# A change to a kernel

A Trainium2 kernel in Tile for eight cores. Each change is traced through the code before it is run; then its result is given, and at the end why.

## The inputs

From the reference program:

~~~python
D_MODEL = 1024
BATCH = 1
SEQ = 1024
DEPTH = 1
CTX_LEN = 256
GRID_W = 64
A_CHUNK = 2 * GRID_W
A_WIDTH = D_MODEL
A_GROUPS = 8
A_GROUP_DIM = A_WIDTH // A_GROUPS
GLA_HEADS = 4
GLA_DK = D_MODEL // 2
GLA_DV = D_MODEL
GLA_HEAD_K = GLA_DK // GLA_HEADS
GLA_HEAD_V = GLA_DV // GLA_HEADS
GLA_GATE_RANK = 16
GLA_TAU = 16.0
GLA_CHUNK = 64
N_EXPERTS = 16
N_EXPERT_GROUPS = 4
EXPERTS_PER_GROUP = N_EXPERTS // N_EXPERT_GROUPS
TOP_K = 2
D_EXPERT = 3 * D_MODEL // 2
MOE_BLOCK = 128
EPS = 1e-6
IN_SIZES = (2 * A_WIDTH, GLA_DK, GLA_DK, GLA_DV, GLA_DV, GLA_GATE_RANK, GLA_GATE_RANK, 2 * D_MODEL)
IN_COLS = sum(IN_SIZES)
kernel_name = "hybrid_gmlp_gla_moe_diffusion_block"
_drawn_inputs = setup_float32
def setup_float32(seed: int = 0) -> dict:
    key = jax.random.key(0)
    ks = iter(jax.random.split(key, 32))
    nrm = lambda shape, std: jax.random.normal(next(ks), shape, jnp.float32) * std
    L = DEPTH
    return {
        "x": nrm((BATCH, SEQ, D_MODEL), 1.0),
        "c": nrm((BATCH, D_MODEL), 1.0),
        "ctx": nrm((BATCH, CTX_LEN, D_MODEL), 1.0),
        "c_ctx": nrm((D_MODEL,), 1.0),
        "w_mod": nrm((L, D_MODEL, 6 * D_MODEL), 0.5 * D_MODEL ** -0.5),
        "b_mod": nrm((L, 6 * D_MODEL), 0.01),
        "g_norm1": 1.0 + nrm((L, D_MODEL), 0.01),
        "g_norm2": 1.0 + nrm((L, D_MODEL), 0.01),
        "w_in": nrm((L, D_MODEL, IN_COLS), D_MODEL ** -0.5),
        "w_gate2": nrm((L, 2, GLA_GATE_RANK, GLA_DK), GLA_GATE_RANK ** -0.5),
        "b_gate2": nrm((L, 2, GLA_DK), 0.1),
        "gla_norm_g": 1.0 + nrm((L, GLA_DV), 0.01),
        "sgu_ln_g": 1.0 + nrm((L, A_WIDTH), 0.01),
        "sgu_ln_b": nrm((L, A_WIDTH), 0.01),
        "sgu_w": nrm((L, A_GROUPS, A_CHUNK, A_CHUNK), A_CHUNK ** -0.5),
        "sgu_b": 1.0 + nrm((L, A_GROUPS, A_CHUNK), 0.01),
        "w_branch_a": nrm((L, A_WIDTH, D_MODEL), A_WIDTH ** -0.5),
        "w_branch_b": nrm((L, GLA_DV, D_MODEL), GLA_DV ** -0.5),
        "b_branch": nrm((L, 2 * D_MODEL), 0.01),
        "w_out": nrm((L, D_MODEL, D_MODEL), D_MODEL ** -0.5),
        "w_router": nrm((D_MODEL, N_EXPERTS), D_MODEL ** -0.5),
        "b_router": nrm((N_EXPERTS,), 0.01),
        "w_exp_gate": nrm((L, N_EXPERTS, D_MODEL, D_EXPERT), D_MODEL ** -0.5),
        "w_exp_up": nrm((L, N_EXPERTS, D_MODEL, D_EXPERT), D_MODEL ** -0.5),
        "w_exp_down": nrm((L, N_EXPERTS, D_EXPERT, D_MODEL), D_EXPERT ** -0.5),
        "g_final": 1.0 + nrm((D_MODEL,), 0.01),
    }
def setup_float32(seed=0):
    import zlib
    import numpy as np
    out = dict(_drawn_inputs(seed))
    spreads = {}
    factors = {'ctx': 3.81,
     'c_ctx': 5.384,
     'g_norm1': 5.775,
     'g_norm2': 18.203,
     'b_gate2': 4.632,
     'gla_norm_g': 99.708,
     'sgu_ln_g': 94.17,
     'sgu_ln_b': 92.332,
     'sgu_b': 64.0,
     'b_branch': 28.855,
     'b_router': 33.769,
     'g_final': 168.021}
    for name, (base, spread) in spreads.items():
        noise = np.random.default_rng([zlib.crc32(name.encode()), seed]).standard_normal(out[name].shape)
        drawn = base * np.exp(spread * noise) if base else spread * noise
        out[name] = __import__('jax').numpy.asarray(drawn.astype(out[name].dtype))
    for name, factor in factors.items():
        out[name] = (out[name] * factor).astype(out[name].dtype)
    return out
def setup_inputs():
    return {k: jnp.asarray(v).astype(jnp.bfloat16) for k, v in setup_float32(0).items()}
~~~

## The kernel

This version passes the check below. Parts that the changes do not touch are left out, as marked.

~~~python
import math
from concourse import mybir
import concourse.bass as bass
from concourse.kernels.custom_comms.mesh import (
    tile_mesh_allgather_device,
    tile_mesh_alltoall_device,
)
BF = mybir.dt.bfloat16
F32 = mybir.dt.float32
I32 = mybir.dt.int32
U32 = mybir.dt.uint32
ALU = mybir.AluOpType
ACTF = mybir.ActivationFunctionType
AXL = mybir.AxisListType
AX = ("core_a", "core_b", "hbm")
RG = [list(range(8))]
EPS = 1e-6
CAP = 192
OV = 64
K = 1024
def input_shard_spec():
    return {
        "x": (None, AX, None),
        "ctx": (None, AX, None),
        "gla_norm_g": (None, AX),
        "w_exp_gate": (None, AX, None, None),
        "w_exp_up": (None, AX, None, None),
        "w_exp_down": (None, AX, None, None),
    }
def kernel(tc, ins, outs):
    nc = tc.nc
    V, S, G, T, SY = nc.vector, nc.scalar, nc.gpsimd, nc.tensor, nc.sync
    sp = tc.sbuf_pool(name="small", bufs=1)
    bp = tc.sbuf_pool(name="big", bufs=1)
    pp = tc.psum_pool(name="ps", bufs=8)
    dp = tc.tile_pool(name="dram", bufs=1, space=bass.MemoryType.DRAM)
    with sp as sp, bp as bp, pp as pp, dp as dp:
        cnt = [0]
        def small(shape, dt=F32, name=None):
            cnt[0] += 1
            return sp.tile(shape, dt, name=name or f"sm{cnt[0]}")
        def big(shape, dt, off, name):
            return bp.tile(shape, dt, offset=int(off * K), name=name)
        def ps(shape, dt=F32):
            cnt[0] += 1
            return pp.tile(shape, dt, name=f"ps{cnt[0]}", tag="ps")
        def rsqrt(out, src, eps=EPS, steps=3):
            shp = [src.shape[0], src.shape[1]]
            v, t = small(shp), small(shp)
            V.tensor_scalar(v[:], src, eps, None, op0=ALU.add)
            yi = out.bitcast(I32)
            V.tensor_scalar(yi, v[:].bitcast(I32), 1, None, op0=ALU.logical_shift_right)
            V.tensor_scalar(yi, yi, -1.0, float(0x5F3759DF), op0=ALU.mult, op1=ALU.add)
            V.tensor_scalar(v[:], v[:], -0.5, None, op0=ALU.mult)
            for _ in range(steps):
                V.tensor_tensor(t[:], out, out, op=ALU.mult)
                V.tensor_tensor(t[:], t[:], v[:], op=ALU.mult)
                V.scalar_tensor_tensor(out, t[:], 1.5, out, op0=ALU.add, op1=ALU.mult)
        def ag(out, in_, stream=None):
            tile_mesh_allgather_device(tc, out, in_, "R p f -> S p R f", replica_groups=RG, stream=stream)
        def split(hi, lo, src):
            S.copy(hi, src)
            V.tensor_tensor(lo, src, hi, op=ALU.subtract)
        def acc(out, pairs, first=True, last=True):
            n = len(pairs)
            for i, (l, r) in enumerate(pairs):
                T.matmul(out, lhsT=l, rhs=r, start=(first and i == 0), stop=(last and i == n - 1))
        order_sp = tc.manual_schedule(engines={mybir.EngineType.SP})
        order_sp.__enter__()
        pid = SY.partition_id()
        hd = pid // 2
        warm = small([128, 3])
        V.memset(warm[:], 0.0)
        S.activation(warm[:, 2:3], warm[:, 2:3], ACTF.Exp)
        cvec = small([128, 2, 8], BF)
        SY.dma_start(out=cvec[:, 0], in_=ins["c"][0].rearrange("(p k) -> p k", k=8))
        SY.dma_start(out=cvec[:, 1], in_=ins["c_ctx"].rearrange("(p k) -> p k", k=8))
        rows = small([64, 128], BF)
        SY.dma_start(out=rows[24:30], in_=ins["b_mod"][0].rearrange("(s q) -> s q", q=1024)[:, bass.ds(pid * 128, 128)])
        S.dma_start(out=rows[0:8], in_=ins["g_norm1"][0].rearrange("(r p) -> r p", p=128))
        wmod = big([128, 6, 8, 128], BF, 118, "wmod")
        wm = ins["w_mod"][0].rearrange("(p k) f -> p k f", k=8)
        xt = big([128, 1024], BF, 130, "xt")
        ct = big([32, 1024], BF, 132, "ct")
        for m in (1, 0):
            SY.dma_start(out=wmod[:, m], in_=wm[:, :, bass.ds(pid * 128 + 1024 * m, 128)])
        S.dma_start(out=xt[:], in_=ins["x"][0])
        S.dma_start(out=ct[:], in_=ins["ctx"][0])
        S.dma_start(out=rows[8:16], in_=ins["g_norm2"][0].rearrange("(r p) -> r p", p=128))
        S.dma_start(out=rows[16:24], in_=ins["g_final"].rearrange("(r p) -> r p", p=128))
        S.dma_start(out=rows[32:33], in_=ins["gla_norm_g"][0].rearrange("(r p) -> r p", p=128))
        SY.dma_start(out=rows[30:31], in_=ins["b_branch"][:, bass.ds(pid * 128, 128)])
        SY.dma_start(out=rows[31:32], in_=ins["b_branch"][:, bass.ds(pid * 128 + 1024, 128)])
        SY.dma_start(out=rows[33:35], in_=ins["b_gate2"][0, :, bass.ds(hd * 128, 128)])
        wi = ins["w_in"][0].rearrange("(k p) f -> p k f", p=128)
        wlr = small([128, 8, 32], BF, "wlr")
        SY.dma_start(out=wlr[:], in_=wi[:, :, 5120:5152])
        winK = big([128, 8, 128], BF, 166, "winK")
        winVV = big([128, 2, 8, 128], BF, 168, "winVV")
        winQ = big([128, 8, 128], BF, 172, "winQ")
        winU = big([128, 8, 128], BF, 174, "winU")
        winB2 = big([128, 3, 8, 128], BF, 176, "winB2")
        def wcols(dst, c0):
            SY.dma_start(out=dst, in_=wi[:, :, bass.ds(c0, 128)])
        wcols(winK[:], hd * 128 + 2560)
        wcols(winVV[:, 0], pid * 128 + 3072)
        def load_mod2():
            for m in range(2, 6):
                SY.dma_start(out=wmod[:, m], in_=wm[:, :, bass.ds(pid * 128 + 1024 * m, 128)])
        wg2 = small([64, 2, 128], BF)
        V.memset(wg2[:], 0.0)
        for d in range(2):
            for a in range(2):
                SY.dma_start(out=wg2[32 * a + 16 * d : 32 * a + 16 * d + 16, d], in_=ins["w_gate2"][0, d, :, bass.ds(hd * 128, 128)])
        ones = small([128, 128], BF, "ones")
        G.memset(ones[:], 1.0)
        ident = small([128, 128], BF, "ident")
        G.affine_select(out=ident[:], in_=ones[:], pattern=[[1, 128]], compare_op=ALU.is_equal, fill=0.0, base=0, channel_multiplier=-1)
        ones_f = small([128, 128], F32, "ones_f")
        G.memset(ones_f[:], 1.0)
        ident_f = small([128, 128], F32, "ident_f")
        V.tensor_copy(ident_f[:], ident[:])
        mask = small([128, 2, 128], BF, "mask")
        G.affine_select(out=mask[:, 0], in_=ones[:], pattern=[[1, 128]], compare_op=ALU.is_ge, fill=0.0, base=0, channel_multiplier=-1)
        G.memset(mask[0:64, 0, 64:128], 0.0)
        G.affine_select(out=mask[:, 1], in_=ones[:], pattern=[[-1, 128]], compare_op=ALU.is_ge, fill=0.0, base=0, channel_multiplier=1)
        G.memset(mask[64:128, 1, 0:64], 0.0)
        tri = small([128, 128], BF, "tri")
        G.affine_select(out=tri[:], in_=ones[:], pattern=[[1, 128]], compare_op=ALU.is_ge, fill=0.0, base=-1, channel_multiplier=-1)
        o256 = small([128, 1], F32, "o256")
        G.memset(o256[:], 1.0 / 256)
        o1024 = small([128, 1], BF, "o1024")
        G.memset(o1024[:], 1.0 / 1024)
        iota = small([128, CAP], BF, "iota")
        G.iota(iota[:], pattern=[[1, CAP]], base=0, channel_multiplier=0, allow_small_or_imprecise_dtypes=True)
        rmask = big([128, 1280], BF, 160.5, "rmask")
        G.memset(rmask[:], 1.0)
        G.memset(rmask[:].rearrange("p (n c) -> p n c", c=64)[:, :, 0:1], 0.0)
        epsb = small([128, 1])
        G.memset(epsb[:], EPS)
        pcol = small([128, 1])
        G.iota(pcol[:], pattern=[[0, 1]], base=0, channel_multiplier=1, allow_small_or_imprecise_dtypes=True)
        rcol = small([128, 8])
        G.iota(rcol[:], pattern=[[1, 8]], base=0, channel_multiplier=0, allow_small_or_imprecise_dtypes=True)
        prc = small([128, 8, 2], BF, "prc")
        V.tensor_copy(prc[:, :, 0:1], pcol[:].unsqueeze(1).broadcast_to([128, 8, 1]))
        V.tensor_copy(prc[:, :, 1], rcol[:])
        io16u, eid = small([128, 16], U32), small([128, 2], U32)
        G.iota(io16u[:], pattern=[[1, 16]], base=0, channel_multiplier=0)
        V.tensor_copy(eid[:], io16u[:, bass.ds(V.partition_id() * 2, 2)])
        io16 = small([128, 16], F32)
        G.iota(io16[:], pattern=[[1, 16]], base=0, channel_multiplier=0, allow_small_or_imprecise_dtypes=True)
        thr = small([128, 16], F32)
        G.iota(thr[:], pattern=[[OV, 16]], base=0, channel_multiplier=0, allow_small_or_imprecise_dtypes=True)
        Mp = small([128, 15, 2], BF, "Mp")
        G.memset(Mp[:], 0.0)
        th = small([128, 2, 8])
        S.activation(th[:], cvec[:], ACTF.Exp, scale=-1.0)
        V.tensor_scalar(th[:], th[:], 1.0, None, op0=ALU.add)
        V.reciprocal(th[:], th[:])
        sc = small([128, 8, 4], BF, "sc")
        scv = sc[:].rearrange("p k c -> p c k")
        V.tensor_tensor(th[:], th[:], cvec[:], op=ALU.mult)
        V.tensor_copy(scv[:, 0:2], th[:])
        V.tensor_tensor(scv[:, 2:4], th[:], scv[:, 0:2], op=ALU.subtract)
        pv = ps([128, 64], BF)
        T.transpose(pv[:, :35], rows[0:35], ident[0:35, 0:35])
        vec = small([128, 35], F32, "vec")
        V.tensor_copy(vec[:], pv[:, :35])
        def modpart(m0, m1):
            n = m1 - m0
            pm = ps([128, n, 4])
            for m in range(m0, m1):
                for k in range(8):
                    T.matmul(pm[:, m - m0], lhsT=wmod[:, m, k], rhs=sc[:, k], start=(k == 0), stop=(k == 7))
            mine = small([128, n, 2], F32)
            V.tensor_tensor(mine[:], pm[:, :, 0:2], vec[:, 24 + m0 : 24 + m1].unsqueeze(2).broadcast_to([128, n, 2]), op=ALU.add)
            V.tensor_tensor(mine[:], mine[:], pm[:, :, 2:4], op=ALU.add)
            mv_ = small([128, 8, n, 2], F32)
            ag(mv_[:].rearrange("p r a b -> p r (a b)"), mine[:].rearrange("p a b -> p (a b)"))
            return mv_
        mod1 = modpart(0, 2)
        xT = small([128, 8, 128], BF, "xT")
        junk = big([128, 1024], F32, 134, "junk")
        ss = small([128, 2])
        V.memset(ss[:], 1024.0)
        own = ((xt, 128, 0), (ct, 32, 1))
        for (src, n, col) in own:
            S.activation(junk[:n], src[:], ACTF.Square, accum_out=ss[:n, col : col + 1])
        V.tensor_scalar(ss[:], ss[:], 1.0 / 1024, None, op0=ALU.mult)
        rr = small([128, 2])
        rsqrt(rr[:], ss[:])
        xr = []
        for (src, n, col) in own:
# ... lines 195 to 197 left out
            for k in range(8):
                T.transpose(pt[:, k], src[:, k * 128 : (k + 1) * 128], ident[:n, :n])
            xsb = xT if col == 0 else big([128, 8, n], BF, 139, "xTc")
            S.copy(xsb[:], pt[:])
            prb = ps([128, n])
# ... lines 203 to 206 left out
        A = small([128, 8, 2])
# ... lines 208 to 229 left out
        KA = [(k, a) for k in range(8) for a in range(2)]
# ... lines 231 to 239 left out
        C_U, C_R, C_GB, C_GA = winU, winB2[:, 0], winB2[:, 1], winB2[:, 2]
        wcols(winQ[:], hd * 128 + 2048)
        wcols(winVV[:, 1], pid * 128 + 1024)
        for i, base in enumerate((4096, 6176, 5152)):
            wcols(winB2[:, i], pid * 128 + base)
        wcols(winU[:], pid * 128)
        load_mod2()
        def wload(nm, off):
            w = big([128, 8, 1024], BF, off, nm)
            for j in range(4):
                SY.dma_start(
                    out=w[:, 2 * j : 2 * j + 2],
                    in_=ins[nm][0].rearrange("(k p) f -> p k f", p=128)[:, 2 * j : 2 * j + 2],
                )
            return w
        def eload(nm_, e, off):
            n = 12 if nm_ == "w_exp_down" else 8
            w = big([128, n, 12288 // n], BF, off, f"{nm_}{e}")
            src = ins[nm_][0, e].rearrange("(k p) f -> p k f", p=128)
            for j in range(0, n, 2):
                SY.dma_start(out=w[:, j : j + 2], in_=src[:, j : j + 2])
            return w
        sgw = big([128, 8, 128], BF, 163, "sgw")
        SY.dma_start(out=sgw[:], in_=ins["sgu_w"][0].rearrange("g t s -> t g s"))
# ... lines 264 to 276 left out
        def load_dn(e, i, off, n=4):
            w = big([128, n, 1024], BF, off, f"down{e}{i}")
            src = ins["w_exp_down"][0, e].rearrange("(k p) f -> p k f", p=128)
            for j in range(0, n, 2):
                SY.dma_start(out=w[:, j : j + 2], in_=src[:, 4 * i + j : 4 * i + j + 2])
            for j in range(n):
                dn[e, 4 * i + j] = w[:, j]
# ... lines 284 to 289 left out
        def half(a, h, k):
            return hT[a][:, 4 * h : 4 * h + 4, k]
        for a2 in range(2):
            V.tensor_copy(hTc[:, :, a2].rearrange("p k r t -> p r k t"), hcx[:, :, :, a2])
# ... lines 294 to 301 left out
        for a in range(2):
            for i, p in enumerate(pkq):
                pass
                acc(p[:], [((winK, winQ)[i // 2][:, k], half(a, i % 2, k)) for k in range(8)], first=(a == 0), last=(a == 1))
        for i, p in enumerate(pkq):
            if i < 2:
                S.copy(kT[:, 256 + 512 * i : 768 + 512 * i], p[:])
            else:
                V.tensor_copy(qT[:, 512 * (i - 2) : 512 * (i - 2) + 512], p[:])
        qb = small([128, 1], F32, "qb")
        V.memset(qb[:], -0.5 * math.log(128.0))
        a0 = big([128, 2, 1280], F32, 74, "a0")
        zm = big([128, 2, 1280], F32, 84, "zm")
        for d in range(2):
            bg = vec[:, 33 + d : 34 + d]
            for j, (t0, n) in enumerate(((0, 256), (256, 512), (768, 512))):
                p = ps([128, 512])
                rhs = lrA[:, :, 128:160] if j == 0 else lrA[:, 4 * j - 4 : 4 * j, 0:128]
                T.matmul(p[:, :n], lhsT=wg2[:, d], rhs=rhs, start=True, stop=True)
                S.activation(a0[:, d, t0 : t0 + n], p[:, :n], ACTF.Abs, bias=bg)
# ... lines 322 to 326 left out
        for d in range(2):
            V.tensor_tensor(zm[:, d], zm[:, d], a0[:, d], op=ALU.subtract)
            if d == 0:
                V.tensor_tensor_scan(b[:, d], rmask[:], zm[:, d], 0.0, op0=ALU.mult, op1=ALU.add)
            else:
                V.tensor_tensor_scan(b[:, d, ::-1], rmask[:], zm[:, d, ::-1], 0.0, op0=ALU.mult, op1=ALU.add)
        dl = small([128, 2, 20], F32, "dl")
# ... lines 334 to 336 left out
        for d in range(2):
            last = 63 if d == 0 else 0
            S.activation(dl[:, d], b[:, d].rearrange("p (n c) -> p n c", c=64)[:, :, last], ACTF.Exp, scale=1.0 / 16)
            S.activation(ki[:, d], b[:, d], ACTF.Exp, scale=-1.0 / 16)
# ... lines 341 to 355 left out
        def cproj(c0, h):
            p = ps([128, 512])
            acc(p[:], [(c0[:, k], half(a, h, k)) for k, a in KA])
            return p
        hb = small([128, 3], F32, "hb")
        V.tensor_scalar(hb[:], vec[:, 30:33], 0.5, None, op0=ALU.mult)
        def gate(gi, c0, h):
            p = cproj(c0, h)
            S.activation(
                sndB[:, 4 * h : 4 * h + 4, 128 * gi : 128 + 128 * gi],
                p[:].rearrange("p (r t) -> p r t", t=128),
                ACTF.Tanh,
                scale=0.5,
                bias=hb[:, gi : gi + 1],
            )
        def rproj(h):
            p = cproj(C_R, h)
            tr = big([128, 512], F32, 32 + 2 * h, f"tr{h}")
            S.activation(tr[:], p[:], ACTF.Tanh, scale=0.5)
            V.scalar_tensor_tensor(tr[:], tr[:], 1.0, p[:], op0=ALU.add, op1=ALU.mult)
            V.tensor_scalar(
                sndB[:, 4 * h : 4 * h + 4, 256:384], tr[:].rearrange("p (r t) -> p r t", t=128), hb[:, 2:3], None, op0=ALU.mult
            )
        mod2 = modpart(2, 6)
        def md(seg, k):
            return mod2[:, k, seg - 2, 0:1]
        for h in range(2):
            p = cproj(C_U, h)
# ... lines 384 to 411 left out
        def state(d, i):
            return st[d][:, i - 1] if i < 4 else Sb[d][:, order[d][i] - 4]
        def steps(g):
            for d in range(2):
# ... lines 416 to 421 left out
                for i in todo:
                    c = order[d][i]
                    kv = kvp[c % 2][:, i % 4 // 2]
                    if i == 0:
                        V.tensor_copy(state(d, 1), kv)
                    else:
                        V.scalar_tensor_tensor(state(d, i + 1), state(d, i), dl[:, d, c : c + 1], kv, op0=ALU.mult, op1=ALU.add)
        steps(0)
# ... lines 430 to 493 left out
        GA_, GB_, SR_ = slice(0, 128), slice(128, 256), slice(256, 384)
        wab.append(wload("w_branch_b", 44))
        wab.append(wload("w_out", 20))
        AT = big([128, 2, 8, 128], BF, 36, "AT")
# ... lines 498 to 516 left out
        def lin(w, src, j):
            p = ps([128, 4, 128])
            for i in range(4):
                d = 4 * j + i
                acc(p[:, i], [(w[:, k, 128 * d : 128 * d + 128], src[:, a, k]) for k, a in KA])
            return p
        gat = big([128, 8, 128], F32, 60, "gat")
        ya = [lin(wab[0], AT, 0)]
# ... lines 525 to 531 left out
        BT = big([128, 2, 8, 128], BF, 82, "BT")
# ... lines 533 to 542 left out
        GT = big([128, 2, 8, 128], BF, 90, "GT")
# ... lines 544 to 579 left out
            acc(pl[:], [((hi, lo)[a][:, k], wr[:, k]) for a in range(2) for k in kk], first=(j == 0), last=(j == 1))
            for k in kk:
                T.transpose(ph[:, k], hi[:, k], ident[:])
        r2 = small([128, 1])
        rsqrt(r2[:], pr2[:], steps=2)
        ag_s = big([128, 1024], BF, 56, "ag_s")
        S.activation(ag_s[:], ph[:].rearrange("p a b -> p (a b)"), ACTF.Copy, scale=r2[:])
        h2d = dp.tile([1024, 1024], BF, name="h2d")
        tile_mesh_allgather_device(tc, h2d[:, 0:512], ag_s[:, 0:512], "R p f -> S (R p) f", replica_groups=RG, stream="b")
        lg = small([128, 16])
        V.scalar_tensor_tensor(lg[:], pl[:], r2[:], cb[:], op0=ALU.mult, op1=ALU.add)
        nm = small([128, 1])
        V.tensor_reduce(nm[:], lg[:], axis=AXL.X, op=ALU.max, negate=True)
        pr_ = small([128, 4, 4])
        S.activation(pr_[:].rearrange("p a b -> p (a b)"), lg[:], ACTF.Exp, bias=nm[:])
        pairs = small([128, 4, 6])
        V.tensor_tensor(pairs[:, :, 0:3], pr_[:, :, 0:3], pr_[:, :, 1:4], op=ALU.add)
        V.tensor_tensor(pairs[:, :, 3:5], pr_[:, :, 0:2], pr_[:, :, 2:4], op=ALU.add)
        V.tensor_tensor(pairs[:, :, 5:6], pr_[:, :, 0:1], pr_[:, :, 3:4], op=ALU.add)
        gs = small([128, 8])
        G.memset(gs[:], -1.0)
        V.tensor_reduce(gs[:, 0:4], pairs[:], axis=AXL.X, op=ALU.max)
        gm, gi_ = small([128, 8]), small([128, 8], U32)
        V.max(gm[:], gs[:])
        V.max_index(gi_[:], gm[:], gs[:])
        gf = small([128, 1])
        V.tensor_copy(gf[:], gi_[:, 0:1])
        gneg = small([128, 4])
        V.tensor_scalar(gneg[:], io16[:, 0:4], gf[:], -3.0, op0=ALU.not_equal, op1=ALU.mult)
        pmk = small([128, 4, 4])
        V.tensor_tensor(pmk[:], pr_[:], gneg[:].unsqueeze(2).broadcast_to([128, 4, 4]), op=ALU.add)
        pf = pmk[:].rearrange("p a b -> p (a b)")
        pay = small([128, 16], U32, "pay")
        V.max(pay[:, 0:8].bitcast(F32), pf)
        V.max_index(pay[:, 8:16], pay[:, 0:8].bitcast(F32), pf)
        pall = small([128, 8, 16], U32, "pall")
        ag(pall[:], pay[:], stream="c")
        tile_mesh_allgather_device(tc, h2d[:, 512:1024], ag_s[:, 512:1024], "R p f -> S (R p) f", replica_groups=RG, stream="b")
        eq = small([128, 2, 8, 2], F32, "eq")
        for i in range(2):
            V.tensor_tensor(
                eq[:, i], pall[:, :, 8 + i : 9 + i].broadcast_to([128, 8, 2]), eid[:].unsqueeze(1).broadcast_to([128, 8, 2]), op=ALU.is_equal
            )
        M = Mp[:, 7:15]
        V.tensor_tensor(M, eq[:, 0], eq[:, 1], op=ALU.add)
        prk = ps([128, 8, 2])
        T.matmul(prk[:], lhsT=tri[:], rhs=M, start=True, stop=False)
        for j in range(1, 8):
            T.matmul(prk[:], lhsT=ones[:], rhs=Mp[:, 7 - j : 15 - j], start=False, stop=(j == 7))
        pc = ps([128, 8, 2])
        T.matmul(pc[:], lhsT=ones[:], rhs=M, start=True, stop=True)
        rk = small([128, 8, 2], F32, "rk")
        V.scalar_tensor_tensor(rk[:], prk[:], 1.0, M, op0=ALU.add, op1=ALU.mult)
        V.tensor_scalar(rk[:], rk[:], -1.0, None, op0=ALU.add)
        P_ = big([128, 8, 2, CAP], BF, 72, "P_")
        PT = big([128, 3, 1024], BF, 80, "PT")
        xs = big([128, 3, 1024], BF, 0, "xs")
        hh = big([128, 2, 12, 256], BF, 86, "hh")
        main = (slice(0, 128), slice(128, 256))
        shared = (slice(128, 256), slice(0, 128))
        pieces = ((0, 4), (4, 2), (6, 2))
        ys = [big([128, 8, n, 128], BF, 98 + 2 * k0, f"ys{k0}") for k0, n in pieces]
        sh2 = mod2[:, :, 1, 0]
        def gather(p, xrow):
            pc_, ix = small([128, 2]), small([128, 1], I32)
            V.tensor_copy(pc_[:], p[:])
            V.scalar_tensor_tensor(ix[:], pc_[:, 1:2], 128.0, pc_[:, 0:1], op0=ALU.mult, op1=ALU.add)
            G.indirect_dma_start(
                out=xrow, out_offset=None, in_=h2d[:, :], in_offset=bass.IndirectOffsetOnAxis(ap=ix[:, 0:1], axis=0)
            )
        def slotsum(parts, rhs):
            p = ps([128, 2])
            for sl, lh, e in parts:
                for r in range(8):
                    T.matmul(p[sl], lhsT=lh(r), rhs=rhs(r, e), start=(r == 0), stop=(r == 7))
            return p
        def tok(r, e):
            return prc[:, r]
        def wt(r, e):
            return whl[:, r, e]
        swt = small([128, 4], F32, "swt")
        blocks = [[(slice(0, 128), lambda r, e=e: P_[:, r, e, 0:128], e)] for e in range(2)]
        blocks.append([(slice(64 * e, 64 * e + 64), lambda r, e=e: P_[:, r, e, 128:192], e) for e in range(2)])
        for r in range(8):
            V.tensor_scalar(P_[:, r, 0], iota[:], rk[:, r, 0:1], None, op0=ALU.is_equal)
        gather(slotsum(blocks[0], tok), xs[:, 0])
        for r in range(8):
            V.tensor_scalar(P_[:, r, 1], iota[:], rk[:, r, 1:2], None, op0=ALU.is_equal)
        gather(slotsum(blocks[2], tok), xs[:, 2])
        gather(slotsum(blocks[1], tok), xs[:, 1])
        whl = small([128, 8, 2, 2], BF, "whl")
        tv = pall[:].bitcast(F32)
        wsum, wn, we = small([128, 8]), small([128, 8, 2]), small([128, 2, 8, 2])
        V.tensor_tensor(wsum[:], tv[:, :, 0], tv[:, :, 1], op=ALU.add)
        V.reciprocal(wsum[:], wsum[:])
        V.tensor_tensor(wn[:], tv[:, :, 0:2], wsum[:].unsqueeze(2).broadcast_to([128, 8, 2]), op=ALU.mult)
        for i in range(2):
            V.tensor_tensor(we[:, i], eq[:, i], wn[:, :, i : i + 1].broadcast_to([128, 8, 2]), op=ALU.mult)
        V.tensor_tensor(we[:, 0], we[:, 0], we[:, 1], op=ALU.add)
        V.tensor_copy(whl[:, :, :, 0], we[:, 0])
        V.tensor_tensor(whl[:, :, :, 1], we[:, 0], whl[:, :, :, 0], op=ALU.subtract)
        for i in range(3):
            V.tensor_reduce(swt[:, i : i + 1], slotsum(blocks[i], wt)[:], axis=AXL.X, op=ALU.add)
        cn, cm = small([128, 2]), small([128, 1])
        V.tensor_reduce(cn[:], pc[:].rearrange("p r e -> p e r"), axis=AXL.X, op=ALU.add)
        V.tensor_tensor(cm[:], cn[:, 0:1], cn[:, 1:2], op=ALU.max)
        nxi = small([128, 2], I32, "nxi")
        V.tensor_scalar(nxi[:, 0:1], cm[:], CAP + 0.5, None, op0=ALU.is_gt)
        for j in range(3):
            G.memset(ys[j][:], 0.0)
        def transposed(dst, p):
            V.tensor_tensor(dst, p, sh2.unsqueeze(2).broadcast_to([128, 8, p.shape[2]]), op=ALU.add)
        def pt_block(dst, get):
            p = ps([128, 8, 128], BF)
            for r in range(8):
                for (sl, src) in get(r):
                    T.transpose(p[sl, r], src, ident[:])
            S.copy(dst, p[:].rearrange("p a b -> p (a b)"))
        for sb in range(2):
            pt_block(PT[:, sb], lambda r: [(slice(0, 128), P_[:, r, sb, 0:128])])
        pt_block(PT[:, 2], lambda r: [(slice(64 * e, 64 * e + 64), P_[:, r, e, 128:192]) for e in range(2)])
        xg = big([128, 8, 2, 256], BF, 72, "xg")
        for sb in (0, 2, 1):
            p = ps([128, 8, 128], BF)
            for d in range(8):
                T.transpose(p[:, d], xs[:, sb, 128 * d : 128 * d + 128], ident[:])
            if sb < 2:
                transposed(xg[:, :, sb, main[sb]], p[:])
            else:
                transposed(xg[:, :, 0, 128:192], p[:, :, 0:64])
                transposed(xg[:, :, 1, 64:128], p[:, :, 64:128])
        gate1 = eload("w_exp_gate", 1, 0)
        up1 = eload("w_exp_up", 1, 24)
        load_dn(1, 1, 56, 8)
        wexp = [(gate0, up0), (gate1, up1)]
        def gate_up(e, src, n, dst):
            for f in range(12):
                p = ps([128, 2, n])
                for i in range(2):
                    w = wexp[e][i]
                    for k in range(8):
                        T.matmul(p[:, i], lhsT=w[:, k, 128 * f : 128 * f + 128], rhs=src(k), start=(k == 0), stop=(k == 7))
                S.activation(dst(f), p[:, 0], ACTF.Silu)
                V.tensor_tensor(dst(f), dst(f), p[:, 1], op=ALU.mult)
        yx = xg[:].rearrange("p a b c -> p (a b c)")[:, 0:3072].rearrange("p (b d) -> p b d", b=3)
        big_cap = nc.values_load(nxi[0:1, 0:1], min_val=0, max_val=1)
        for arm in tc.Switch(big_cap, 2, "cap"):
            if arm == 0:
                gate_up(0, lambda k: xg[:, k, 0, 0:192], CAP, lambda f: hh[:, 0, f, 0:192])
                gate_up(1, lambda k: xg[:, k, 1, 64:256], CAP, lambda f: hh[:, 1, f, 64:256])
                for j in range(2):
                    p = ps([128, 512])
                    cs_ = slice(512 * j, 512 * j + 512)
                    for f in range(12):
                        T.matmul(p[0:64], lhsT=hh[:, 0, f, 128:192], rhs=dn[0, f][:, cs_], start=(f == 0), stop=(f == 11))
                        T.matmul(p[64:128], lhsT=hh[:, 1, f, 64:128], rhs=dn[1, f][:, cs_], start=(f == 0), stop=(f == 11))
                    V.tensor_scalar(yx[:, 2, cs_], p[:], swt[:, 2:3], None, op0=ALU.mult)
                continue
            sp_, cap, colr = small([128, 1]), small([128, 2]), small([128, 8, 2], F32)
            V.tensor_scalar(sp_[:], cn[:, 0:1], -128.0, 0.0, op0=ALU.add, op1=ALU.max)
            V.tensor_scalar(sp_[:], sp_[:], 128.0, None, op0=ALU.min)
            V.tensor_scalar(cap[:, 0:1], sp_[:], 128.0, None, op0=ALU.add)
            V.tensor_scalar(cap[:, 1:2], sp_[:], -1.0, 256.0, op0=ALU.mult, op1=ALU.add)
            V.tensor_scalar(colr[:], rk[:], 127.5, -1024.0, op0=ALU.is_lt, op1=ALU.mult)
            V.scalar_tensor_tensor(colr[:], rk[:], -128.0, colr[:], op0=ALU.add, op1=ALU.add)
            V.tensor_scalar(colr[:, :, 1], colr[:, :, 1], sp_[:], None, op0=ALU.add)
            P2 = big([128, 8, 128], BF, 114, "P2")
            xs2 = big([128, 1024], BF, 116, "xs2")
            for r in range(8):
                V.tensor_scalar(P2[:, r], iota[:, 0:128], colr[:, r, 0:1], None, op0=ALU.is_equal)
                V.scalar_tensor_tensor(P2[:, r], iota[:, 0:128], colr[:, r, 1:2], P2[:, r], op0=ALU.is_equal, op1=ALU.add)
            gather(slotsum([(slice(0, 128), lambda r: P2[:, r], 0)], tok), xs2[:])
            pw4 = ps([128, 2, 2])
            for r in range(8):
                T.matmul(pw4[:], lhsT=P2[:, r], rhs=whl[:, r], start=(r == 0), stop=(r == 7))
            w2, own, mk = small([128, 2]), small([128, 1]), mask
            V.tensor_reduce(w2[:], pw4[:], axis=AXL.X, op=ALU.add)
            V.tensor_tensor(own[:], pcol[:], sp_[:], op=ALU.is_lt)
            V.tensor_tensor(w2[:, 0:1], w2[:, 0:1], w2[:, 1:2], op=ALU.subtract)
            V.scalar_tensor_tensor(swt[:, 2:3], w2[:, 0:1], own[:], w2[:, 1:2], op0=ALU.mult, op1=ALU.add)
            V.tensor_scalar(mk[:, 0], iota[:, 0:128], sp_[:], None, op0=ALU.is_lt)
            V.tensor_scalar(mk[:, 1], iota[:, 0:128], sp_[:], None, op0=ALU.is_ge)
            pt_block(PT[:, 2], lambda r: [(slice(0, 128), P2[:, r])])
            p = ps([128, 8, 128], BF)
            for d in range(8):
                T.transpose(p[:, d], xs2[:, 128 * d : 128 * d + 128], ident[:])
            for e in range(2):
                xsh = xg[:, :, e, shared[e]]
                transposed(xsh, p[:])
                V.tensor_tensor(xsh, xsh, mk[:, e : e + 1].broadcast_to([128, 8, 128]), op=ALU.mult)
            for e in range(2):
                gate_up(e, lambda k: xg[:, k, e], 256, lambda f: hh[:, e, f])
            ex, gt, nxf = small([128, 2]), small([128, 2, 16]), small([128, 2])
            V.tensor_tensor(ex[:], cn[:], cap[:], op=ALU.subtract)
            for e in range(2):
                V.tensor_scalar(gt[:, e], thr[:], ex[:, e : e + 1], None, op0=ALU.is_lt)
            V.tensor_reduce(nxf[:], gt[:], axis=AXL.X, op=ALU.add)
            V.tensor_tensor(nxi[:, 1:2], nxf[:, 0:1], nxf[:, 1:2], op=ALU.max)
            V.tensor_scalar(cap[:], cap[:], -float(OV), None, op0=ALU.add)
            V.tensor_tensor(rk[:], rk[:], cap[:].unsqueeze(1).broadcast_to([128, 8, 2]), op=ALU.subtract)
            nx = nc.values_load(nxi[0:1, 1:2], min_val=0, max_val=14)
            with tc.If(nx > 0):
                with tc.For_i(0, nx, 1):
                    fl = xg[:].rearrange("p a b c -> p (a b c)")
                    Po = fl[:, 0:1024].rearrange("p (r e c) -> p r e c", r=8, e=2)
                    PTo, xso = fl[:, 1024:2048], fl[:, 2048:3072]
                    xgo = fl[:, 3072:4096].rearrange("p (k e c) -> p k e c", k=8, e=2)
                    hho = big([128, 2, 12, OV], BF, 114, "hho")
                    V.tensor_scalar(rk[:], rk[:], -float(OV), None, op0=ALU.add)
                    for r in range(8):
                        for e in range(2):
                            V.tensor_scalar(Po[:, r, e], iota[:, 0:OV], rk[:, r, e : e + 1], None, op0=ALU.is_equal)
                    ob = [(slice(64 * e, 64 * e + 64), lambda r, e=e: Po[:, r, e], e) for e in range(2)]
                    gather(slotsum(ob, tok), xso)
                    V.tensor_reduce(swt[:, 3:4], slotsum(ob, wt)[:], axis=AXL.X, op=ALU.add)
                    pt_block(PTo, lambda r: [(slice(64 * e, 64 * e + 64), Po[:, r, e]) for e in range(2)])
                    p = ps([128, 8, 128], BF)
                    for d in range(8):
                        T.transpose(p[:, d], xso[:, 128 * d : 128 * d + 128], ident[:])
                    for e in range(2):
                        transposed(xgo[:, :, e], p[:, :, 64 * e : 64 * e + 64])
                    for e in range(2):
                        gate_up(e, lambda k: xgo[:, k, e], OV, lambda f: hho[:, e, f])
                    for j, (k0, n) in enumerate(pieces):
                        cs_ = slice(128 * k0, 128 * (k0 + n))
                        p = ps([128, 128 * n])
                        for e in range(2):
                            acc(p[64 * e : 64 * e + 64], [(hho[:, e, f], dn[e, f][:, cs_]) for f in range(12)])
                        V.tensor_scalar(xso[:, cs_], p[:], swt[:, 3:4], None, op0=ALU.mult)
                        for d in range(n):
                            for th_ in range(2):
                                p = ps([128, 512])
                                dd = k0 + d
                                T.matmul(p[:], lhsT=xso[:, 128 * dd : 128 * dd + 128], rhs=PTo[:, 512 * th_ : 512 * th_ + 512], start=True, stop=True)
                                ysl = ys[j][:, 4 * th_ : 4 * th_ + 4, d]
                                V.scalar_tensor_tensor(ysl, p[:].rearrange("p (r t) -> p r t", t=128), md(5, dd), ysl, op0=ALU.mult, op1=ALU.add)
            for j in range(2):
                p = ps([128, 512])
                cs_ = slice(512 * j, 512 * j + 512)
                acc(p[:], [(hh[:, e, f, shared[e]], dn[e, f][:, cs_]) for e in range(2) for f in range(12)])
                V.tensor_scalar(yx[:, 2, cs_], p[:], swt[:, 2:3], None, op0=ALU.mult)
        gfb = big([128, 1024], BF, 142, "gfb")
        SY.dma_start(out=gfb[:], in_=ins["g_final"].rearrange("(a d) -> a d", a=1).broadcast_to([128, 1024]))
        yr = [big([128, 8, n, 128], BF, 118 + 2 * k0, f"yr{k0}") for k0, n in pieces]
        def down(j):
            k0, n = pieces[j]
            cs_ = slice(128 * k0, 128 * (k0 + n))
            for e in range(2):
                p = ps([128, 128 * n])
                acc(p[:], [(hh[:, e, f, main[e]], dn[e, f][:, cs_]) for f in range(12)])
                V.tensor_scalar(yx[:, e, cs_], p[:], swt[:, e : e + 1], None, op0=ALU.mult)
        def combine(j):
            k0, n = pieces[j]
            for d in range(n):
                for th_ in range(2):
                    p = ps([128, 512])
                    dd = k0 + d
                    acc(p[:], [(yx[:, sb, 128 * dd : 128 * dd + 128], PT[:, sb, 512 * th_ : 512 * th_ + 512]) for sb in range(3)])
                    ysl = ys[j][:, 4 * th_ : 4 * th_ + 4, d]
                    V.scalar_tensor_tensor(ysl, p[:].rearrange("p (r t) -> p r t", t=128), md(5, dd), ysl, op0=ALU.mult, op1=ALU.add)
            tile_mesh_alltoall_device(
                tc, yr[j][:].rearrange("p r k t -> p r (k t)"), ys[j][:].rearrange("p r k t -> p r (k t)"), replica_groups=RG, stream="bcd"[j]
            )
        def gather_x1(j):
            k0, n = pieces[j]
            p = ps([128, 128 * n])
            for i in range(n):
                T.matmul(p[:, 128 * i : 128 * i + 128], lhsT=x1[:, k0 + i], rhs=ident_f[:], start=(i == 0), stop=False, skip_group_check=True)
            return p
        def gather_sum(j, p):
            k0, n = pieces[j]
            for i in range(n):
                for r in range(8):
                    T.matmul(p[:, 128 * i : 128 * i + 128], lhsT=yr[j][:, r, i], rhs=ident[:], start=False, stop=False, skip_group_check=True)
            T.matmul(p[:], lhsT=ones[0:1, :], rhs=zrow[:, 0 : 128 * n], start=False, stop=True, skip_group_check=True)
            S.activation(junk2[:, 0 : 128 * n], p[:], ACTF.Square, accum_out=ssf[:, j : j + 1])
        zrow = big([1, 512], BF, 138, "zrow")
        G.memset(zrow[:], 0.0)
        junk2 = big([128, 512], F32, 134, "junk2")
        ssf = small([128, 3])
        down(0)
        combine(0)
        down(1)
        combine(1)
        down(2)
        x2 = [gather_x1(j) for j in range(3)]
        combine(2)
        S.activation(warm[:, 1:2], hh[:, 1, 11, 128:129], ACTF.Sqrt, scale=0.0, bias=1.0)
        for j in range(3):
            gather_sum(j, x2[j])
        r3 = small([128, 1])
        V.tensor_reduce(r3[:], ssf[:], axis=AXL.X, op=ALU.add)
        S.activation(r3[:], r3[:], ACTF.Sqrt, scale=1.0 / 1024, bias=epsb[:])
        V.reciprocal(r3[:], r3[:])
        ov = outs[0][0].rearrange("(r p) d -> p r d", p=128)
        for j in range(2):
            oo = big([128, 512], BF, 136 + j, f"oo{j}")
            for (k0, n), p in zip(pieces, x2):
                if k0 // 4 == j:
                    c = 128 * k0
                    V.scalar_tensor_tensor(
                        oo[:, c - 512 * j : c - 512 * j + 128 * n], p[:], r3[:], gfb[:, c : c + 128 * n], op0=ALU.mult, op1=ALU.mult
                    )
            oall = big([128, 8, 512], BF, 144 + 8 * j, f"oall{j}")
            ag(oall[:], oo[:], stream="bc"[j])
            SY.dma_start(out=ov[:, :, 512 * j : 512 * j + 512], in_=oall[:])
        order_pe.__exit__(None, None, None)
~~~

## The check

Each version is built for the chip and then run in the instruction-level simulator with its race detector on. The run must end, and the outputs must be finite and agree with the reference within bounds. A version can fail by a data race, a semaphore race, a deadlock, NaN or inf, wrong values, a read of memory that it has not written, or a refusal by the build. The simulator fills memory that was never written with NaN and refuses most reads of bytes that still belong to an earlier tile. Tile gives a tile its slot at its first write; tiles of one tag take their slots in the order in which the code first writes them, while other ready work may be reordered; a deadlock over slots is found when the kernel is built.

## Change 1, to the kernel above

~~~diff
--- before.py
+++ after.py
@@ -41,8 +41,16 @@
             return sp.tile(shape, dt, name=name or f"sm{cnt[0]}")
         def big(shape, dt, off, name):
             return bp.tile(shape, dt, offset=int(off * K), name=name)
+        rot = []
         def ps(shape, dt=F32):
             cnt[0] += 1
+            if rot:
+                n = math.prod(shape[1:])
+                v = rot[cnt[0] % len(rot)][: shape[0]]
+                v = (v if dt == F32 else v.bitcast(dt))[:, 0:n]
+                if len(shape) == 3:
+                    v = v.rearrange("p (a b) -> p a b", b=shape[2])
+                return v
             return pp.tile(shape, dt, name=f"ps{cnt[0]}", tag="ps")
         def rsqrt(out, src, eps=EPS, steps=3):
             shp = [src.shape[0], src.shape[1]]
@@ -722,18 +730,19 @@
                 S.activation(dst(f), p[:, 0], ACTF.Silu)
                 V.tensor_tensor(dst(f), dst(f), p[:, 1], op=ALU.mult)
         yx = xg[:].rearrange("p a b c -> p (a b c)")[:, 0:3072].rearrange("p (b d) -> p b d", b=3)
+        psh = [ps([128, 512]) for _ in range(2)]
+        for p in psh:
+            V.memset(p[:, 0:1], 0.0)
         big_cap = nc.values_load(nxi[0:1, 0:1], min_val=0, max_val=1)
         for arm in tc.Switch(big_cap, 2, "cap"):
             if arm == 0:
                 gate_up(0, lambda k: xg[:, k, 0, 0:192], CAP, lambda f: hh[:, 0, f, 0:192])
                 gate_up(1, lambda k: xg[:, k, 1, 64:256], CAP, lambda f: hh[:, 1, f, 64:256])
-                for j in range(2):
-                    p = ps([128, 512])
+                for j, p in enumerate(psh):
                     cs_ = slice(512 * j, 512 * j + 512)
                     for f in range(12):
                         T.matmul(p[0:64], lhsT=hh[:, 0, f, 128:192], rhs=dn[0, f][:, cs_], start=(f == 0), stop=(f == 11))
                         T.matmul(p[64:128], lhsT=hh[:, 1, f, 64:128], rhs=dn[1, f][:, cs_], start=(f == 0), stop=(f == 11))
-                    V.tensor_scalar(yx[:, 2, cs_], p[:], swt[:, 2:3], None, op0=ALU.mult)
                 continue
             sp_, cap, colr = small([128, 1]), small([128, 2]), small([128, 8, 2], F32)
             V.tensor_scalar(sp_[:], cn[:, 0:1], -128.0, 0.0, op0=ALU.add, op1=ALU.max)
@@ -780,6 +789,7 @@
             nx = nc.values_load(nxi[0:1, 1:2], min_val=0, max_val=14)
             with tc.If(nx > 0):
                 with tc.For_i(0, nx, 1):
+                    rot.extend([ps([128, 512]) for _ in range(5)])
                     fl = xg[:].rearrange("p a b c -> p (a b c)")
                     Po = fl[:, 0:1024].rearrange("p (r e c) -> p r e c", r=8, e=2)
                     PTo, xso = fl[:, 1024:2048], fl[:, 2048:3072]
@@ -813,11 +823,12 @@
                                 T.matmul(p[:], lhsT=xso[:, 128 * dd : 128 * dd + 128], rhs=PTo[:, 512 * th_ : 512 * th_ + 512], start=True, stop=True)
                                 ysl = ys[j][:, 4 * th_ : 4 * th_ + 4, d]
                                 V.scalar_tensor_tensor(ysl, p[:].rearrange("p (r t) -> p r t", t=128), md(5, dd), ysl, op0=ALU.mult, op1=ALU.add)
-            for j in range(2):
-                p = ps([128, 512])
+            rot.clear()
+            for j, p in enumerate(psh):
                 cs_ = slice(512 * j, 512 * j + 512)
                 acc(p[:], [(hh[:, e, f, shared[e]], dn[e, f][:, cs_]) for e in range(2) for f in range(12)])
-                V.tensor_scalar(yx[:, 2, cs_], p[:], swt[:, 2:3], None, op0=ALU.mult)
+        for j, p in enumerate(psh):
+            V.tensor_scalar(yx[:, 2, 512 * j : 512 * j + 512], p[:], swt[:, 2:3], None, op0=ALU.mult)
         gfb = big([128, 1024], BF, 142, "gfb")
         SY.dma_start(out=gfb[:], in_=ins["g_final"].rearrange("(a d) -> a d", a=1).broadcast_to([128, 1024]))
         yr = [big([128, 8, n, 128], BF, 118 + 2 * k0, f"yr{k0}") for k0, n in pieces]
~~~

### Trace

1. Hunks in order.
(a) `rot = []`, and a branch in `ps`: while `rot` is non-empty, `ps` returns a view of `rot[cnt[0] % len(rot)]` and no new tile of tag "ps".
(b) `psh`: two [128, 512] F32 tiles (one bank each) taken before the Switch; column 0 is zeroed by VectorE.
(c) Arm 0: the shared-block matmuls write `psh[j]`; the evacuation into `yx[:, 2, cs_]` goes away.
(d) Loop body: five [128, 512] tiles enter `rot`.
(e) Arm 1's end: `rot.clear()`, the shared matmuls write `psh[j]`, and the evacuation goes away.
(f) After the Switch: two `V.tensor_scalar` from `psh` into `yx[:, 2]`, scaled by `swt[:, 2:3]`.

2. How is `rot` filled? In `rot.extend([ps([128, 512]) for _ in range(5)])` the list is complete before `extend` runs, so all five calls see an empty `rot` and reach `pp.tile(...)`. Five real tiles result. The body of `For_i` is traced once, so `extend` runs once. Arm 0 is traced before arm 1, with `rot` empty, and `rot.clear()` stands right after the `If` block. `down`, `combine` and `gather_x1` therefore get pool tiles again.

3. Slots against `bufs=8`. `psh` holds two from its memset to the read after the Switch. Arm 0: six remain for `gate_up`, which keeps one tile per trip, released by the SiLU and the multiply. Arm 1 before the loop: `slotsum`, `pw4`, `pt_block`, the transposes and `gate_up`, each consumed before the next is needed; six suffice. Inside the loop: 2 + 5 = 7 of 8. Of earlier tiles, `pc` is last read by the `cn` reduction, and `prk` by `rk`, both before the Switch, so both slots are free. After the Switch: the two `psh` tiles are read first, then `down(0)` starts. `x2` takes three later, when `psh` is released. No cycle over slots appears. Some tiles of lines left out cannot be seen; the printed later code uses `x2` and temporaries only.

4. Are the views the right shape and size? The calls in the loop: `ps([128, 2])` gives n = 2. `ps([128, 8, 128], BF)` gives n = 1024; the F32 [128, 512] view bitcast to BF has 1024 columns, exactly the bank. `ps([128, 2, 64])` gives n = 128, F32. `ps([128, 128 * n])` gives 512, 256, 256. `ps([128, 512])` gives 512. Nothing exceeds 2 KiB. `math.prod` has its import at the top. Three-dimensional shapes are split by `rearrange("p (a b) -> p a b", b=shape[2])`, so `p[:, i]`, `p[sl, r]` and `p[:, :, 64 * e : 64 * e + 64]` index as before. `p[sl]` with `slice(64, 128)` and `p[:]` are valid on a view too. A transpose output keeps bf16, the dtype of its input, as the Trainium skill's PSUM page wants.

5. Does the rotation hand out a view whose old content is still needed? `cnt` also counts `small` calls, so the index need not advance by one. `gather` draws two `small`s after `slotsum(ob, tok)`: if that `ps` had cnt = c, the next `slotsum` has c + 3, a different tile; even an equal index would matter only if the old value were read afterwards. Check each: `slotsum(ob, tok)` is read by `V.tensor_copy(pc_[:], p[:])` before the next `ps`. `slotsum(ob, wt)` goes straight into the reduce. `pt_block` ends with `S.copy`. The transposed `p` is read by both `transposed` calls before `gate_up`. In `gate_up`, trip f = 0 takes c, f = 5 takes the same tile c + 5; f = 0's SiLU and multiply precede it in the trace. f = 23 over both experts behaves alike. In the down part, `p` is read into `xso` before the inner `ps`, and each inner `p` is read by the `ysl` update. In program order no old value is read late, so reuse is only a dependency between accesses of one tile, and those are tracked by tile and bank.

6. `has_written` state on reused banks. Every accumulation in the loop begins with `start`: `slotsum` per slice, on quadrants 0-1 and 2-3; `gate_up` per `p[:, i]`, the first group complete before the second clears the bits; `acc` on partitions 0-63 and 64-127. A start clears bits and not data, so the completed `p[:, 0]` survives the start of `p[:, 1]`. A bank last filled by bf16 transposes is overwritten at a start as well. Stale bytes outside the written columns are not read, since each reader covers the view that was just written: `[:, 0:2]` after `slotsum` with both halves, all 1024 bf16 columns after eight transposes.

7. Loop trips. In trip 1, 2 and the last the five tiles are first written within the body and their last readers are within it, so their releases fall inside the body too. `rot` is not referenced after the loop, thanks to the `clear`. With `nx = 0` the `If` body is skipped and no slot is left held.

8. `psh`: is every byte that is read after the Switch written? Arm 0 writes `p[0:64]` and `p[64:128]` over 512 columns, both with start at f = 0, 12 steps each, in disjoint quadrants, so the interleaved groups do not clear each other. Arm 1 runs `acc` with 24 pairs over [128, 512]. Both arms cover all 128 × 512 words. The column-0 memset is overwritten by the start. It is a VectorE write of 4-byte elements, legal in PSUM; VectorE and TensorE on one bank are ordered by the tile's dependency. The memset's purpose is the first write outside the arms, so the slot is owned before the Switch.

9. Is the bank disturbed between? While `psh` is live its two slots cannot be given to `gate_up` or the loop. In arm 1 the loop takes other banks.

10. The moved read. `swt[:, 2:3]` comes from `slotsum(blocks[2], wt)` on arm 0 and from the `scalar_tensor_tensor` on arm 1; both precede the Switch's end. Each is `small` F32 [128, 1]. One PSUM input and one pointer scalar on VectorE is legal.

11. `yx[:, 2]` aliases columns 2048-3071 of `xg`. Its old place came after the `gate_up` reads; the new place is later still, after both arms and after the loop's use of `fl`. Could the write lose `yx[:, 0]` or `yx[:, 1]`? Those are written by `down`, afterwards, in columns 0-2047. `combine(0)` reads `yx[:, sb]` for all three, after the move. The order holds by tracking on one tile.

12. Precision is unchanged: F32 PSUM scaled into bf16 as before, same operands in the same order. The matmuls on TensorE keep their sequence, with VectorE work merely moved out.

13. Weighing: the riskiest new access is `V.tensor_scalar(yx[:, 2, ...], p[:], ...)` after the Switch, reading PSUM written in either arm. It is closed by full coverage in both arms and by the memset that fixes the slot beforehand. Next is the tile reuse through `rot`, closed by step 5 and by `rot.clear()`. What remains is the builder's treatment of tiles across arms. The forecast is that the version passes.

Verdict before the run: it passes the check (chance of passing: 83 in 100).

### Result

The version passed the check.

## Why change 1 passed

A near version deadlocked:

~~~text
concourse.bass_interp.DeadlockException: Deadlock detected!
Tile ps258_3237 (needed by I-3206, BassTileConditionalBlock from kernel.py::782) is waiting for a slot of tag 'ps' of pool 'ps' (bufs=8); only 2 of that tag's slots are held (by ps194_2119, ps195_2120), but this control-flow block can't start until as many are free as its body uses.
If the tiles on a line above must be live at the same time, raise bufs= for their tag or give some of them another tag.
Core 0, ins I-3890, InstMatmult from kernel.py::67 deadlocked waiting for instruction I-3206, BassTileConditionalBlock from kernel.py::782 to start in instruction I-3890
[cut]
~~~

From that version to this one:

~~~diff
--- before.py
+++ after.py
@@ -42,6 +42,14 @@
         def big(shape, dt, off, name):
             return bp.tile(shape, dt, offset=int(off * K), name=name)
+        rot = []
         def ps(shape, dt=F32):
             cnt[0] += 1
+            if rot:
+                n = math.prod(shape[1:])
+                v = rot[cnt[0] % len(rot)][: shape[0]]
+                v = (v if dt == F32 else v.bitcast(dt))[:, 0:n]
+                if len(shape) == 3:
+                    v = v.rearrange("p (a b) -> p a b", b=shape[2])
+                return v
             return pp.tile(shape, dt, name=f"ps{cnt[0]}", tag="ps")
         def rsqrt(out, src, eps=EPS, steps=3):
@@ -782,4 +790,5 @@
             with tc.If(nx > 0):
                 with tc.For_i(0, nx, 1):
+                    rot.extend([ps([128, 512]) for _ in range(5)])
                     fl = xg[:].rearrange("p a b c -> p (a b c)")
                     Po = fl[:, 0:1024].rearrange("p (r e c) -> p r e c", r=8, e=2)
@@ -815,4 +824,5 @@
                                 ysl = ys[j][:, 4 * th_ : 4 * th_ + 4, d]
                                 V.scalar_tensor_tensor(ysl, p[:].rearrange("p (r t) -> p r t", t=128), md(5, dd), ysl, op0=ALU.mult, op1=ALU.add)
+            rot.clear()
             for j, p in enumerate(psh):
                 cs_ = slice(512 * j, 512 * j + 512)
~~~

The place that decides it is the block at `with tc.If(nx > 0):`. The rule comes from the message: a control-flow block "can't start until as many are free as its body uses". `psh` is written by the memsets before the Switch and read after it, so two of the eight slots of tag "ps" are held throughout.

In the near version each `ps` call in the loop body made a tile: 4 outside `gate_up`, 24 in it, 3 per-piece ones and 16 inner ones, 47 in all, sharing eight slots. With two held, six were free; since the block could not start, its body counted as needing more than six. The held ps194_2119 and ps195_2120 are `psh`: counting the `ps` and `small` calls on from 195, the first `ps` of the loop body is number 258, the tile that the message names. The matmul I-3890, likely a shared one into `psh` after the loop, waits for the block while `psh` waits for that matmul and for the later read: a cycle found while building.

Here `rot.extend([ps([128, 512]) for _ in range(5)])` makes five tiles, and every later `ps` in the body returns a view of one of them. The need is 5, and 2 + 5 = 7 fits in 8. `rot.clear()` then returns later calls to the pool. How the builder reserves slots for the Switch arms is not printed.

On a chip. No chip run of this version is shown, and a pass in the simulator leaves that open.

The trace in hindsight. Step 3 decided it with "2 + 5 = 7 of 8". It counted simultaneously live tiles and did not state that the block needs its body's slots free before it starts; its release argument, "each consumed before the next is needed", would also have cleared the near version's loop body. The number it reached is nevertheless the one that matters.

Step 6 is false in "all 1024 bf16 columns after eight transposes" for `pt_block(PTo, ...)`: two slices for each of 8 values of r make 16 transposes; eight holds for the `xso` transposes. Coverage is still complete.

Step 7's "no slot left held" when `nx = 0` is a guess about the builder. The pass settles the doubt in step 13 about tiles across arms for this build and simulator only.

To carry over. When PSUM tiles of one tag are kept live across a Tile If or loop that does not use them, and the body's own tiles of that tag are all first written within it, add them to the slots of that tag that the block's body uses, since the block starts only when that many are free; releases inside the body do not help it start.
